# A change to a kernel

A Trainium2 kernel in raw Bass. Each change is traced through the code before it is run; then its result is given, and at the end why.

## The inputs

From the reference program:

~~~python
D_MODEL = 1024
BATCH = 1
SEQ = 512
DEPTH = 1
DEC_BATCH = 8
DEC_SEQ = 8
PAST_LEN = 2048
PAGE_SIZE = 128
N_HEADS = 8
HEAD_DIM = 128
HD_ATT = N_HEADS * HEAD_DIM
ATT_SCALE = HEAD_DIM ** -0.5
N_IDX_HEADS = 8
IDX_DIM = 64
IDX_SCALE = IDX_DIM ** -0.5 * N_IDX_HEADS ** -0.5
TOPK_MAX = 256
Q_BLOCK = 32
N_BUCKETS = 32
MAX_DISTANCE = 128
CHUNK = 128
SG_GROUPS = 8
SG_GROUP_DIM = 128
D_SG = SG_GROUPS * SG_GROUP_DIM
D_FF = 2816
CONV_W = 3
EPS = 1e-6
IN_SPLIT_SIZES = (HD_ATT, HD_ATT, HD_ATT, N_IDX_HEADS * IDX_DIM, N_IDX_HEADS, IDX_DIM, D_SG, D_SG, D_MODEL, D_MODEL)
W_IN_COLS = sum(IN_SPLIT_SIZES)
kernel_name = 'hybrid_dsa_gmlp_convffn_step'
_drawn_inputs = setup_inputs
def setup_inputs(seed: int = 0) -> dict:
    key = jax.random.key(seed)
    ks = jax.random.split(key, 24)
    f32 = jnp.float32
    n_pages = PAST_LEN // PAGE_SIZE
    n_used = DEC_BATCH * n_pages
    n_phys = n_used + n_used // 4
    def nrm(k, shape, scale=1.0):
        return jax.random.normal(k, shape, f32) * scale
    page_table = jax.random.permutation(ks[6], n_phys)[:n_used].reshape(DEC_BATCH, n_pages).astype(jnp.int32)
    return {
        'x_prompt': nrm(ks[0], (BATCH, SEQ, D_MODEL)),
        'x_sample': nrm(ks[1], (DEC_BATCH, DEC_SEQ, D_MODEL)),
        'cache_k': nrm(ks[2], (DEPTH, n_phys, PAGE_SIZE, N_HEADS, HEAD_DIM)),
        'cache_v': nrm(ks[3], (DEPTH, n_phys, PAGE_SIZE, N_HEADS, HEAD_DIM)),
        'cache_idx_k': nrm(ks[4], (DEPTH, n_phys, PAGE_SIZE, IDX_DIM)),
        'state_ffn_conv': nrm(ks[5], (DEPTH, DEC_BATCH, CONV_W - 1, 2 * D_FF)),
        'page_table': page_table,
        'rel_bias': nrm(ks[7], (N_BUCKETS, N_HEADS), 0.5),
        'norm_mix_g': 1.0 + nrm(ks[8], (DEPTH, D_MODEL), 0.05),
        'w_in': nrm(ks[9], (DEPTH, D_MODEL, W_IN_COLS), D_MODEL ** -0.5),
        'sg_norm_g': 1.0 + nrm(ks[10], (DEPTH, D_SG), 0.05),
        'sg_w_s': nrm(ks[11], (DEPTH, SG_GROUPS, CHUNK, CHUNK), CHUNK ** -0.5),
        'sg_b': 1.0 + nrm(ks[12], (DEPTH, SG_GROUPS, CHUNK), 0.05),
        'w_branch_a': nrm(ks[13], (DEPTH, HD_ATT, D_MODEL), HD_ATT ** -0.5),
        'w_branch_b': nrm(ks[14], (DEPTH, D_SG, D_MODEL), D_SG ** -0.5),
        'w_out': nrm(ks[15], (DEPTH, D_MODEL, D_MODEL), D_MODEL ** -0.5),
        'norm_ffn_g': 1.0 + nrm(ks[16], (DEPTH, D_MODEL), 0.05),
        'w_up': nrm(ks[17], (DEPTH, D_MODEL, 2 * D_FF), D_MODEL ** -0.5),
        'ffn_conv_w': nrm(ks[18], (DEPTH, CONV_W, 2 * D_FF), CONV_W ** -0.5),
        'ffn_conv_b': nrm(ks[19], (DEPTH, 2 * D_FF), 0.01),
        'w_down': nrm(ks[20], (DEPTH, D_FF, D_MODEL), D_FF ** -0.5),
        'norm_final_g': 1.0 + nrm(ks[21], (D_MODEL,), 0.05),
    }
def setup_inputs(seed=0):
    import zlib
    import numpy as np
    out = dict(_drawn_inputs(seed))
    spreads = {}
    factors = {'sg_b': 3.138, 'ffn_conv_b': 8.0}
    for name, (base, spread) in spreads.items():
        noise = np.random.default_rng([zlib.crc32(name.encode()), seed]).standard_normal(out[name].shape)
        drawn = base * np.exp(spread * noise) if base else spread * noise
        out[name] = jnp.asarray(drawn.astype(out[name].dtype))
    for name, factor in factors.items():
        out[name] = (out[name] * factor).astype(out[name].dtype)
    return out
~~~

## The kernel

This version passes the check below. Parts that the changes do not touch are left out, as marked.

~~~python
import math
from contextlib import ExitStack
import numpy as np
import concourse.bass as bass
from concourse import mybir
F32 = mybir.dt.float32
F32R = mybir.dt.float32r
I32 = mybir.dt.int32
ALU = mybir.AluOpType
ACT = mybir.ActivationFunctionType
AX_X = mybir.AxisListType.X
P = 128
D = 1024
KT = D // P
TP = 512
NB_, NS = 8, 8
TS = NB_ * NS
T = TP + TS
HALF = T // 2
R = 5
H, HD = 8, 128
IDX = 64
PAGE, NPAGES = 128, 16
PAST = PAGE * NPAGES
NKEY = PAST + NS
NPG = NPAGES + 1
NCOL = NPG * PAGE
HKEY = PAST // 2 + NS
FF = 2816
FB = FF // P
TOPK_P, TOPK_S = 128, 256
EPS = 1e-6
ATT_SCALE = HD ** -0.5
IDX_SCALE = IDX ** -0.5 * 8 ** -0.5
NEG = -float(2 ** 120)
MARK = -3.4028234663852886e38
ARENA = 16512
BIASW = 384
COL = dict(q=0, k=1024, v=2048, iq=3072, iw=3584, ik=3592, su=3656, sv=4680, ga=5704, gb=6728)
SP_OFF = [0, 128, 384, 768]
SP_COLS = 1280
_CONST = [('ident', 128), ('newcausal', 8), ('newblock', 64), ('caus', 128), ('bd', 64), ('rep', 64),
          ('swap', 128), ('dup', 128), ('selp', 512), ('selT', 256), ('hmask', 8), ('bucket', BIASW), ('lane', 8)]
KEPT = 6
# ... lines 45 to 48 left out
NCONST = _at
NKEPT = sum(w for _, w in _CONST[:KEPT])
def shape_constants():
    c = np.zeros((P, NCONST), np.float32)
    def put(name, a):
        o, w = COFF[name]
        a = np.asarray(a, np.float32).reshape(a.shape[0], -1)
        c[:a.shape[0], o:o + w] = a
# ... lines 57 to 74 left out
    put('newcausal', np.where(t[None, :] <= np.tile(t, 2 * NB_)[:, None], 0.0, NEG))
    b = np.repeat(np.arange(NB_), NS)
    put('newblock', np.tile(np.where(b[:, None] == b[None, :], 0.0, NEG), (2, 1)))
# ... lines 78 to 80 left out
    put('rep', (t[:, None] == np.tile(t, NB_)[None, :]).astype(np.float32))
# ... lines 82 to 87 left out
    put('lane', np.tile(2 * (i % 32)[:, None], (1, 8)))
    return c
def hybrid_kernel(nc, x_prompt, x_sample, cache_k, cache_v, cache_idx_k, state_ffn_conv, page_table, rel_bias,
# ... lines 91 to 95 left out
    bias_scr = nc.dram_tensor("bias_scratch", (P, H, BIASW), F32, kind="Internal").ap()
    mask_scr = nc.dram_tensor("mask_scratch", (TS, NCOL), F32, kind="Internal").ap()
    sv_scr = nc.dram_tensor("sv_scratch", (R, P, D), F32, kind="Internal").ap()
    side_scr = {k: nc.dram_tensor(f"{k}_scratch", (P, KT, T), F32, kind="Internal").ap() for k in ('ga', 'gb', 'su')}
    x_scr = [nc.dram_tensor(f"x_scratch{i}", (P, KT, T), F32, kind="Internal").ap() for i in range(2)]
    class Singles:
        def __init__(self, banks):
            self.banks, self.fills, self.slots = banks, 0, {}
        def add(self, *name):
            self.slots[name] = (self.fills, self.fills % self.banks, self.fills // self.banks)
            self.fills += 1
    class Pairs:
        def __init__(self):
            self.uses, self.at, self.slots = [0, 0], 0, {}
        def add(self, *name, at=None):
            at = self.at if at is None else at
            self.slots[name] = (at, self.uses[at])
            self.uses[at] += 1
            self.at = 1 - at
    single, pair = Singles(4), Pairs()
    def rows(*cs):
        return [('sv', c, r) for c in cs for r in range(R)]
    side = ([('ga', c) for c in range(8)] + [('gb', c) for c in range(4)] + rows(0, 1)
            + [('gb', c) for c in range(4, 8)] + [('su', c) for c in range(6)] + rows(2, 3)
            + [('su', c) for c in range(6, 8)])
    side_at, todo = {}, list(side)
    def steps(tile):
        return KT if tile[0] == 'sv' else 2 * KT
# ... lines 124 to 128 left out
    def quota(place):
        if place[0] == 'V':
            return 2 if place[3] % (4 if place[1] == 0 else 2) == 1 else 1
        if place[0] == 'K':
            return 4 + place[3]
        return {'start': 32, 'softmax': 16, 'end': 16}[place[0]]
# ... lines 135 to 173 left out
    single.add('s1n')
    pair.add('ssn', at=0)
    for c in range(8):
        pair.add('k', c)
    for r in range(R):
        for q in range(2):
            single.add('kt', r, q)
    for c in range(4):
        for r in range(R):
            pair.add('v', c, r)
    for r in range(4):
        single.add('pl', 0, r)
    for h in range(H + 1):
        if h < H:
            if h + 1 < H:
                for r in range(4):
                    single.add('pl', h + 1, r)
        if h:
            single.add('pv', h - 1)
        if h < H:
            for r in range(4):
                single.add('pt', h, r)
    for place in places:
        for tile, first, _ in part_at[place]:
            if first == 0:
                pair.add(*tile)
    for G in range(2):
        single.add('kl', G, NPAGES)
# ... lines 202 to 210 left out
    for c in range(8):
        pair.add('wa', c)
    single.add('w', 0)
    single.add('w', 1)
# ... lines 215 to 237 left out
    NW, NH = 3, 2
    chunks, slot_value, chunk_list = {}, [0] * NW, []
    def add_chunk(name, loads, last_tile):
        n = len(chunk_list)
        slot_value[n % NW] += 16 * loads
        chunks[name] = (n, slot_value[n % NW])
        chunk_list.append((name, last_tile))
# ... lines 245 to 263 left out
    DOWN = [(0, 0), (1, 0), (0, 1), (1, 1)] + [(c, kh) for c in range(2, 8) for kh in range(2)]
# ... lines 265 to 267 left out
    with ctx:
        def at(name, off, words, dt=F32, rows=P):
            return nc.alloc_sbuf_tensor_at(name, [rows, words], dt, offset=ARENA + 4 * off)
        def blocks(a, n):
            return a.rearrange("p (n c) -> p n c", n=n)
        BLK = KT * T
# ... lines 274 to 288 left out
        ST = at("ST", o_st, 120)
        VT = at("VT", o_vt, 200)
        ones = at("ones", o_ones, P)
        PTAB = at("PTAB", o_ptab, NB_ * NPAGES, I32, 1)
        CST = at("CST", o_cst, NCONST)
        NBr = blocks(at("NBr", o_nbr, 272)[:, :], 2)
        W = [at(f"W{i}", o_w + 2048 * i, 2048) for i in range(NW)]
        WL = [at(f"WL{i}", o_w + 2048 * i, 2048, F32R) for i in range(NW)]
        WH = [at(f"WH{i}", o_wh + 2048 * i, 2048, F32R) for i in range(NH)]
        R1 = at("R1", o_r1, 9728)
        R2 = at("R2", o_r2, 4608)
        SR = at("SR", o_sr, NCOL)
        R3 = at("R3", o_r3, 7424)
        RB = at("RB", o_rb, 2048)
        IKWT = blocks(at("IKWT", o_ikw, 360)[:, :], 5)
        IWS = blocks(at("IWS", o_ikw + 360, 40)[:, :], 5)
        KROW = at("KROW", o_ikw + 400, 32, I32)
        PROW = at("PROW", o_rb, 32, I32)
        class Act:
            def __init__(self, name, hi, lo, n=KT):
                self.whole = blocks(at(name, lo, n * T)[:, :], n)
                self.hi = blocks(at(name + "_hi", hi, n * T, F32R)[:, :], n)
                self.lo = blocks(at(name + "_lo", lo, n * T, F32R)[:, :], n)
            def hi_block(self, k):
                return self.hi[:, k, :]
            def lo_block(self, k):
                return self.lo[:, k, :]
            def whole_block(self, k):
                return self.whole[:, k, :]
# ... lines 318 to 322 left out
        GAT = blocks(at("GAT", o_xl, BLK)[:, :], KT)
        GBT = blocks(at("GBT", o_xh, BLK)[:, :], KT)
# ... lines 325 to 327 left out
        SQ = [blocks(at(f"SQ{i}", o, BLK)[:, :], KT) for i, o in enumerate((o_xh, o_r1, o_x))]
        YN = SQ[2]
        xT = [xT0, xT1, xT2]
        oaT, obT, mT = oa.whole, ob.whole, mg.whole
        NG = 18
        GA = [[at(f"G{i}{s}", o, 2 * T * n, d) for i, (o, n) in enumerate(((o_r1, NG), (o_xh, FB - NG)))]
              for s, d in (("", F32), ("_hilo", F32R))]
        o_conv = o_r1 + 2 * T * NG
        CV = at("CV", o_conv, 4752)
        RSF = at("RSF", o_conv + 4752, T)
        STH = at("STH", o_tmp, 1496)
        STG = at("STG", o_tmp, 2 * T)
        KNEW = blocks(STG[:, 128:640], H)
        stage = [STG[:, T * i:T * i + T] for i in range(2)]
        def gated(f, part):
            g, i = (0, f) if f < NG else (1, f - NG)
            return GA[1][g][:, 2 * T * i + T * part:2 * T * i + T * part + T]
        def gated_whole(f):
            g, i = (0, f) if f < NG else (1, f - NG)
            return GA[0][g][:, 2 * T * i + T:2 * T * i + 2 * T]
        def const(name, rows=P):
            o, w = COFF[name]
            return CST[0:rows, o:o + w]
        ident = const('ident')
        XL = blocks(R1[:, 0:5120], 5)
        BV = blocks(R1[:, 5120:8192], H)
        RBB = blocks(R1[0:32, 8192:9216], H)
        VR = blocks(R1[:, 9216:9472], 2)
        RBT = R1[0:32, 9472:9480]
        iqT = blocks(R2[:, 0:2304], 4)
        IKW = R2[:, 2304:2880]
        IKPAD = blocks(R2[:, 2880:3904], 2)
        MS = R3[:, 0:SP_COLS]
        IQB = blocks(R3[:, 1280:1792], 4)
        IQSW = blocks(R3[:, 1792:2048], 4)
        IKN = [R3[:, 2048 + 512 * i:2560 + 512 * i].rearrange("p (j a d) -> p j a d", j=4, a=2) for i in range(4)]
        IKT = [R3[:, 4096 + 512 * i:4608 + 512 * i] for i in range(2)]
        RL = [R3[:, 5120 + 512 * i:5632 + 512 * i] for i in range(2)]
        RL2 = [R3[:, 6144 + 512 * i:6656 + 512 * i] for i in range(2)]
        SWM = blocks(R3[:, 7168:7424], 4)
        IKNEW = blocks(ST[:, 0:32], 4)
        RLN = ST[:, 32:64]
        TMP32 = blocks(ST[:, 64:96], 4)
        IWC = ST[:, 96:100]
        MAX8P = ST[:, 100:108]
        M8 = ST[TS:P, 16:24]
        EDGE, ABOVE, EQUAL, ALLOWED, SECOND = (ST[:, i:i + 1] for i in range(5))
        RS = [SR[:, 0:T], RSF[:, :], RSF[:, :]]
        S, S1 = SR[:, 0:HKEY], SR[:, NCOL - HKEY:NCOL]
        MASK = SR[:, 0:NCOL - 1024]
        BEST, OTHER = STG[:, 640:896], STG[:, 896:1152]
        BT = blocks(RB[:, 0:2048], H)
        qT = blocks(R2[:, :], H)
        V = blocks(R1[:, 0:4096], 4)
        kT = blocks(R1[:, 4096:8704], H)
        Vn = R1[:, 8704:9728]
        MB = R3[:, 1280:2560]
        L = [R3[:, 2560 + 1280 * i:3840 + 1280 * i] for i in range(2)]
        PT = blocks(R3[:, 5120:7168], 4)
        KO = [R3[:, 5120 + 1024 * i:6144 + 1024 * i] for i in range(2)]
        ring = [R1[:, 1024 * i:1024 * i + 1024] for i in range(8)]
        LS = blocks(R2[:, 0:2 * NCOL], 2)
        OS = [blocks(R2[:, 256 * i:256 * i + 256], 2) for i in range(2)]
        MG = SR
        QN = blocks(R1[:, 8192:8704], H)
        NBd = [R2[:, 4352:4608], at("NBd1", o_ikw, 256)[:, :]]
        PTs = R3[:, 0:2 * NCOL].rearrange("p (g k c) -> p g k c", g=2, k=NPG)
        QB = R3[:, 4352:6400].rearrange("p (g h j c) -> p g h j c", g=2, h=H, j=4)
        kTn = blocks(R3[:, 6400:7424], H)
        KH = [R1[:, 2048 * i:2048 * i + 2048] for i in range(4)]
        KTB = [blocks(a, 2) for a in (RB[:, 0:2048], R3[:, 0:2048], R3[:, 2048:4096])]
        SV = blocks(R1[:, 4608:9728], 5)
        SG = R3[:, 0:1024]
        SB = blocks(R3[:, 1024:2048], 8)
        WS = blocks(R3[:, 2048:3072], 8)
        WT = blocks(R3[:, 3072:4096], 8)
        BD = blocks(R3[0:TS, 4096:4608], 8)
        TMPS = [SR[:, 576 * i:576 * i + 576] for i in range(2)]
        JUNK = SR[:, 1152:2176]
        HPb = [[CV[:, 594 * (2 * i + k):594 * (2 * i + k) + 594] for k in range(2)] for i in range(2)]
        CB = [[CV[:, 2376 + 592 * (2 * i + k):2968 + 592 * (2 * i + k)] for k in range(2)] for i in range(2)]
        SRAW = blocks(R1[:, 5760:6528], 6)
        STT_ = STH[:, 0:704]
        HCP = STH[:, 704:792]
        HCS = STH[:, 792:1496]
        CO = blocks(RB[:, 0:896], 7)
        YO = blocks(R1[:, 0:1024 * R], R)
        MX = [ST[:, 24 + 16 * i:28 + 16 * i] for i in range(2)]
        NM = [ST[:, 28 + 16 * i:32 + 16 * i] for i in range(2)]
        SU = [ST[:, 32 + 16 * i:36 + 16 * i] for i in range(2)]
        RC = [ST[:, 36 + 16 * i:40 + 16 * i] for i in range(2)]
        SS = ST[:, 60:65]
        PEAKS = blocks(ST[:, 112:118], 2)
        PS = ctx.enter_context(nc.psum_tensor("PS", [P, 8, 512], F32))
        sems = {}
        def S_(name):
            if name not in sems:
                sems[name] = ctx.enter_context(nc.semaphore(name))
            return sems[name]
# ... lines 427 to 435 left out
        def bank(*n):
            return PS[:, 4 + single.slots[n][1], :]
        def pbank(*n):
            return PS[:, 2 * pair.slots[n][0]:2 * pair.slots[n][0] + 2, :]
        def ptile(*n):
            return pbank(*n)[:, :, 0:HALF]
        def halves(a):
            return a.rearrange("p (a t) -> p a t", a=2)
        def filled(e, *n):
            if n in single.slots:
                e.wait_ge(single_filled, single.slots[n][0] + 1)
            else:
                at, use = pair.slots[n]
                e.wait_ge(pair_filled[at], use + 1)
        def drained(e, *n):
            if n in single.slots:
                e.wait_ge(single_drained[single.slots[n][1]], single.slots[n][2] + 1)
            else:
                at, use = pair.slots[n]
                e.wait_ge(pair_drained[at], use + 1)
        def claim(e, *n):
            if n in single.slots:
                _, k, use = single.slots[n]
                if use:
                    e.wait_ge(single_drained[k], use)
            else:
                k, use = pair.slots[n]
                if use:
                    e.wait_ge(pair_drained[k], use)
        def drains(*n):
            return single_drained[single.slots[n][1]] if n in single.slots else pair_drained[pair.slots[n][0]]
        def width(r):
            return P if r < 4 else TS
        def chunk_used(e, n):
            name, last_tile = chunk_list[n]
            if name[0] == 'dn' and name[2] == 0:
                e.wait_ge(S_("down_halves"), name[1] + 1)
            else:
                filled(e, *last_tile)
        def key_freed(e, G, n):
            if n >= 4:
                e.wait_ge(S_("k_transposed"), 32 * G + n - 3)
            elif G:
                e.wait_ge(S_("v_pages_used"), 64 * G - 6 + 2 * n)
            elif n == 2:
                filled(e, 'pv', H - 1)
                e.wait_ge(S_("v_stored"), 32)
        def page_freed(e, G, n):
            if n < 8:
                e.wait_ge(S_("k_transposed"), 32 * G + 29 + n // 2)
            else:
                e.wait_ge(S_("v_pages_used"), 64 * G + n - 7)
        def next_chunk(tile):
            n = chunk_of(tile)
            return chunk_list[n + NW][0] if chunk_list[n][1] == tile else None
        def chunk_of(tile):
            return chunks[(tile[0], tile[1])][0] if tile[0] == 'sv' else chunks[(tile[0], tile[1] // 2)][0]
        def chunk_words(name):
            return {'ikw': 72 * KT, 'dn': 11 * P}.get(name[0], 256 * KT)
        POOL_SPLITS = ('k', 'v')
# ... lines 496 to 500 left out
        def split_low(e, *name):
            n, c = chunks[name][0], chunk_words(name)
            e.wait_ge(S_("high_ready"), n + 1)
            e.tensor_tensor(WL[n % NW][:, 0:c], W[n % NW][:, 0:c], WH[n % NH][:, 0:c].bitcast(F32),
                            ALU.subtract).then_inc(low_count[name][0], 1)
        def down_splits(c):
            return (4 + c,) if c < 2 else (2 * c + 2, 2 * c + 3) if c < 7 else ()
# ... lines 508 to 522 left out
            def after(*tile):
                for n in first.get(tile, ()):
                    if n + 1 < len(chunk_list):
                        split(*chunk_list[n + 1][0])
            return after
        def page_id(e, b, kp):
            return e.value_load(PTAB[0:1, b * NPAGES + kp:b * NPAGES + kp + 1], min_val=0, max_val=n_phys - 1)
        def idx_pages(e, s, a):
            kc, p = s // 4, s % 4
            for j in range(4):
                v = page_id(e, 2 * p + a, 4 * kc + j)
                e.dma_start(IKN[s % 4][:, j, a, :], cache_idx_k[0, bass.ds(v, 1), :, :].rearrange("o p d -> (o p) d"))\
                    .then_inc(idx_in[a][s % 4], 16)
        def load_page(e, G, n):
            page_freed(e, G, n)
            v = page_id(e, 4 * G + n // 16, n % 16)
            e.dma_start(ring[(n + 4) % 8], cache_v[0, bass.ds(v, 1)].rearrange("o p h d -> (o p) (h d)"))\
                .then_inc(page_in[n % 8], 16)
        def load_keys(e, G, n):
            key_freed(e, G, n)
            kp, a = n // 2, n % 2
            e.indirect_dma_start(out=KH[(n + 2) % 4], out_offset=None,
                                 in_=cache_k[0].rearrange("n (k r) h d -> (n k) (r h d)", r=2),
                                 in_offset=bass.IndirectOffsetOnAxis(ap=KROW[:, 16 * G + kp:16 * G + kp + 1], axis=0),
                                 element_offset=2 * D * a).then_inc(key_in[n % 4], 16)
# ... lines 548 to 611 left out
            def side_loads(*place):
                for tile in side_at.get(place, ()):
                    name = next_chunk(tile)
                    if name:
                        load_chunk(name)
# ... lines 617 to 692 left out
        def _(pool):
            steps = [0]
            def link(ins):
                steps[0] += 1
                ins.then_inc(S_("pool_step"), 1)
                pool.wait_ge(S_("pool_step"), steps[0])
# ... lines 699 to 754 left out
            def bias_mask(h):
                for r in range(4):
                    if h:
                        drained(pool, 'pl', h - 1, r)
                    o = SP_OFF[r] + P * (r - 1)
                    if r > 1:
                        pool.tensor_scalar(MB[:, SP_OFF[r]:o], MS[:, SP_OFF[r]:o], BT[:, h, 0:1], None, ALU.add)
                    if r == 0:
                        last = pool.tensor_tensor(MB[:, 0:128], MS[:, 0:128], BT[:, h, 128:256], ALU.add)
                    else:
                        last = pool.tensor_tensor(MB[:, o:o + 256], MS[:, o:o + 256], BT[:, h, :], ALU.add)
                    last.then_inc(S_("bias_mask_ready"), 1)
# ... lines 767 to 777 left out
            pool.wait_ge(S_("k_stored1"), 32)
            filled(pool, 'pl', H - 1, 3)
            link(pool.tensor_copy(KNEW, kT[:, :, TP:T]))
            link(pool.tensor_copy(QN, qT[:, :, TP:T]))
            load_keys(pool, 0, 0)
            load_keys(pool, 0, 1)
            filled(pool, 'pv', H - 1)
            drained(pool, 'pv', H - 1)
            pool.memset(QB, 0.0).then_inc(S_("queries_cleared"), 1)
            load_keys(pool, 0, 2)
            load_keys(pool, 0, 3)
# ... lines 789 to 820 left out
            def squares_sum(i):
                for k in range(1, 7):
                    pool.wait_ge(S_("squares_act"), (0, 4, 12)[i] + k + 1)
                    pool.tensor_tensor(SQ[i][:, 0, :], SQ[i][:, 0, :], SQ[i][:, k, :], ALU.add)\
                        .then_inc(S_("squares_summed"), 1)
                    pool.wait_ge(S_("squares_summed"), 6 * i - 6 + k)
# ... lines 827 to 854 left out
        def _(pe):
            def done(ins, *n):
                ins.then_inc(single_filled if n in single.slots else pair_filled[pair.slots[n][0]], 1)
            def split(name, width, nk=KT):
                n = chunks[name][0]
                pe.wait_ge(*low_count[name])
                return (blocks(WH[n % NH][:, 0:nk * width], nk), blocks(WL[n % NW][:, 0:nk * width], nk))
            def products(out, wts, cols, x, k, n, tokens, first, last):
                hi, lo = wts
                pe.matmul(out, hi[:, k, cols], x.hi_block(n)[:, tokens], start=first, stop=False)
                pe.matmul(out, hi[:, k, cols], x.lo_block(n)[:, tokens], start=False, stop=False)
                return pe.matmul(out, lo[:, k, cols], x.hi_block(n)[:, tokens], start=False, stop=last)
            def project3(name, wts, cols, x, ready=None):
                claim(pe, *name)
                m = cols.stop - cols.start
                for a in range(2):
                    for k in range(KT):
                        if ready and a == 0:
                            ready(k)
                        last = products(ptile(*name)[0:m, a, :], wts, cols, x, k, k,
                                        slice(HALF * a, HALF * a + HALF), k == 0, k == KT - 1)
                done(last, *name)
            def column(c):
                return slice(P * (c % 2), P * (c % 2) + P)
            def rms_sum(i, k):
# ... lines 880 to 885 left out
                for a in range(2):
# ... lines 887 to 890 left out
                    if k == KT - 1:
                        done(last, 'rms', i, a)
            def row_tile(kind, c, r, first=0, last=KT):
                hi, lo = split((kind, c), 256)
                if first == 0:
                    claim(pe, kind, c, r)
                out, t = pbank(kind, c, r)[0:width(r), 0, 0:256], slice(P * r, P * r + width(r))
                for k in range(first, last):
                    pe.matmul(out, xn1.hi_block(k)[:, t], hi[:, k, :], start=(k == 0), stop=False)
                    pe.matmul(out, xn1.hi_block(k)[:, t], lo[:, k, :], start=False, stop=False)
                    end = pe.matmul(out, xn1.lo_block(k)[:, t], hi[:, k, :], start=False, stop=(k == KT - 1))
                if last == KT:
                    done(end, kind, c, r)
            def column_tile(kind, c, first=0, last=2 * KT):
                wts = split((kind, c // 2), 256)
                if first == 0:
                    claim(pe, kind, c)
                for n in range(first, last):
                    a, k = n // KT, n % KT
                    end = products(ptile(kind, c)[:, a, :], wts, column(c), xn1, k, k,
                                   slice(HALF * a, HALF * a + HALF), k == 0, k == KT - 1)
                if last == 2 * KT:
                    done(end, kind, c)
            def side_parts(*place):
                for tile, first, last in part_at[place]:
                    (row_tile if tile[0] == 'sv' else column_tile)(*tile, first, last)
            pe.wait_ge(S_("ident_in"), 16)
            for r in range(R):
                pe.wait_ge(S_(f"x_in{r}"), 16)
# ... lines 920 to 1021 left out
            def prompt_logits(h):
                for r in range(4):
                    claim(pe, 'pl', h, r)
                    done(pe.matmul(bank('pl', h, r)[:, 0:P * (r + 1)], qT[:, h, P * r:P * r + P],
                                   kT[:, h, 0:P * (r + 1)], start=True, stop=True), 'pl', h, r)
            for c in range(4):
                if c == 3:
                    prompt_logits(0)
                for r in range(R):
                    row_tile('v', c, r)
            drained(pe, 'v', 3, 4)
            for h in range(H + 1):
                if h < H:
                    if h + 1 < H:
                        prompt_logits(h + 1)
                if h:
                    drained(pe, 'pt', h - 1, 3)
                    claim(pe, 'pv', h - 1)
                    for s in range(4):
                        last = pe.matmul(bank('pv', h - 1)[:, P * s:TP], V[:, s, HD * (h - 1):HD * h],
                                         PT[:, s, P * s:TP], start=(s == 0), stop=(s == 3), skip_group_check=True)
                    done(last, 'pv', h - 1)
                if h < H:
                    for r in range(4):
                        pe.wait_ge(S_("probs_ready"), 4 * h + r + 1)
                        claim(pe, 'pt', h, r)
                        for s in range(r + 1):
                            last = pe.transpose(bank('pt', h, r)[:, P * s:P * s + P],
                                                L[h % 2][:, SP_OFF[r] + P * s:SP_OFF[r] + P * s + P], ident)
                        done(last, 'pt', h, r)
            side_parts('start')
            for G in range(2):
                if G == 0:
# ... lines 1055 to 1204 left out
        def _(act):
            def split_high(*name):
                n, value = chunks[name]
                act.wait_ge(weights_in[n % NW], value)
                if n >= NH:
                    chunk_used(act, n - NH)
                c = chunk_words(name)
                act.activation(WH[n % NH][:, 0:c], W[n % NW][:, 0:c], ACT.Copy).then_inc(S_("high_ready"), 1)
            def square(i, kind, c):
                if kind:
                    drained(act, kind, c)
                act.activation(SQ[i][:, c, :], xT[i][:, c, :], ACT.Square).then_inc(S_("squares_act"), 1)
            def root(i):
                drained(act, 'rms', i, 0)
                drained(act, 'rms', i, 1)
                act.activation(RS[i], RS[i], ACT.Sqrt).then_inc(S_("rms_root"), 1)
            def high(x, k, ready, value, signal):
                act.wait_ge(S_(ready), value)
                act.activation(x.hi_block(k), x.whole_block(k), ACT.Copy).then_inc(S_(signal), 1)
            after = split_after(split_high)
            def side_tile(*tile):
# ... lines 1226 to 1241 left out
            def sides(*place):
                for tile in side_at.get(place, ()):
                    side_tile(*tile)
            def query(c):
                after('q', c)
                filled(act, 'q', c)
                act.activation(halves(qT[:, c, :]), ptile('q', c), ACT.Copy, scale=ATT_SCALE).then_inc(drains('q', c), 1)
            for r in range(R):
                filled(act, 'x', r, 0)
                act.activation(xT0[:, 0:4, P * r:P * r + width(r)], blocks(bank('x', r, 0), 4)[:, :, 0:width(r)],
                               ACT.Copy).then_inc(drains('x', r, 0), 1)
            drained(act, 'x', R - 1, 0)
            for k in range(4):
# ... lines 1255 to 1257 left out
            for h in range(H):
                filled(act, 'bias', h)
                act.activation(BV[:, h, :], bank('bias', h)[:, 0:BIASW], ACT.Copy).then_inc(drains('bias', h), 1)
            for k in range(KT):
                high(xn1, k, "xn_whole", k + 1, "xn_high")
            for m in range(4):
                after('iq', m)
                filled(act, 'iq', m)
                act.activation(halves(iqT[:, m, :]), ptile('iq', m), ACT.Copy).then_inc(drains('iq', m), 1)
            after('ikw')
            filled(act, 'ikw')
            act.activation(halves(IKW[0:72, :]), ptile('ikw')[0:72], ACT.Copy).then_inc(drains('ikw'), 1)
            k = 0
            for r in range(1, 4):
# ... lines 1272 to 1278 left out
            for s in range(18):
                if s < 16:
                    filled(act, 't', s)
                    if s >= 2:
                        filled(act, 's1', s - 2)
                    act.activation(IKT[s % 2], bank('t', s), ACT.Copy).then_inc(drains('t', s), 1)
                if 1 <= s < 17:
                    filled(act, 's1', s - 1)
# ... lines 1287 to 1292 left out
                    act.activation(RL2[(s - 1) % 2], bank('s1', s - 1), ACT.Relu).then_inc(drains('s1', s - 1), 1)
                if s % 2 == 1 and s < 16:
                    query(s // 2)
            filled(act, 's1n')
            act.activation(RLN, bank('s1n')[:, 0:32], ACT.Relu).then_inc(drains('s1n'), 1)
            act.wait_ge(S_("bias_out"), 16)
            for c in range(8):
                after('k', c)
                filled(act, 'k', c)
                act.activation(halves(kT[:, c, :]), ptile('k', c), ACT.Copy).then_inc(drains('k', c), 1)
            for r in range(R):
                for q in range(2):
                    filled(act, 'kt', r, q)
                    if r >= 2 and q == 0:
                        act.wait_ge(S_(f"k_stored{r % 2}"), 16 * (r // 2))
                    act.activation(KO[r % 2][0:width(r), 512 * q:512 * q + 512], bank('kt', r, q)[0:width(r)],
                                   ACT.Copy).then_inc(drains('kt', r, q), 1)
            def prompt_exp(h):
                act.wait_ge(S_("max_ready"), h + 1)
                for r in range(4):
                    n, o = P * (r + 1), SP_OFF[r]
                    last = act.activation(L[h % 2][:, o:o + n], L[h % 2][:, o:o + n], ACT.Exp,
                                          bias=NM[h % 2][:, r:r + 1], accum_out=SU[h % 2][:, r:r + 1])
                last.then_inc(S_("exp_done"), 1)
            for c in range(4):
# ... lines 1318 to 1322 left out
                if c == 3:
                    after('v', 3, 0)
                    prompt_exp(0)
                for r in range(R):
                    if c < 3:
                        after('v', c, r)
                    filled(act, 'v', c, r)
                    dst = V[:, r, 256 * c:256 * c + 256] if r < 4 else Vn[0:TS, 256 * c:256 * c + 256]
                    act.activation(dst, pbank('v', c, r)[0:width(r), 0, 0:256], ACT.Copy).then_inc(drains('v', c, r), 1)
            for h in range(H + 1):
                if h:
                    filled(act, 'pv', h - 1)
                    if h == 1:
                        act.wait_ge(S_("x_out"), 16)
                    act.activation(oaT[:, h - 1, 0:TP], bank('pv', h - 1), ACT.Copy).then_inc(drains('pv', h - 1), 1)
                if h < H:
                    if h == 0:
                        act.wait_ge(S_("k_stored0"), 48)
                        act.wait_ge(S_("k_stored1"), 32)
                    for r in range(4):
                        filled(act, 'pt', h, r)
                        act.activation(PT[:, 0:r + 1, P * r:P * r + P], blocks(bank('pt', h, r), 4)[:, 0:r + 1, :],
                                       ACT.Copy).then_inc(drains('pt', h, r), 1)
                    if h + 1 < H:
                        prompt_exp(h + 1)
            act.wait_ge(S_("queries_cleared"), 1)
            for G in range(2):
                for bb in range(4):
                    for j in range(4):
                        t = TP + 32 * G + 8 * bb
                        last = act.activation(QB[32 * bb:32 * bb + 32, G, :, j, 8 * bb:8 * bb + 8],
                                              qT[32 * j:32 * j + 32, :, t:t + 8], ACT.Copy)
            last.then_inc(S_("sample_queries"), 1)
            act.wait_ge(S_("sample_mask"), 1)
            act.dma_start(mask_scr[:, 0:1024], MASK[0:TS, 0:1024]).then_inc(S_("mask_out"), 16)
            act.dma_start(mask_scr[:, 1024:NCOL], MASK[TS:P, :]).then_inc(S_("mask_out"), 16)
# ... lines 1359 to 1387 left out
            for g in range(8):
                act.activation(oa.hi_block(g), oa.whole_block(g), ACT.Copy).then_inc(S_("oa_high"), 1)
            sides('end')
            after('wa', 0)
# ... lines 1392 to 1412 left out
            def gated_high(f):
                act.wait_ge(S_("act_whole"), f + 1)
                act.activation(gated(f, 0), gated_whole(f), ACT.Copy).then_inc(S_("act_high"), 1)
            for f in range(FB):
                for k in range(2):
# ... lines 1418 to 1451 left out
        def _(dve):
            steps = [0]
            def link(ins):
                steps[0] += 1
                ins.then_inc(S_("dve_step"), 1)
                dve.wait_ge(S_("dve_step"), steps[0])
            def low(x, k, ready, value, signal):
                dve.wait_ge(S_(ready), value)
                dve.tensor_tensor(x.lo_block(k), x.whole_block(k), x.hi_block(k).bitcast(F32), ALU.subtract)\
                    .then_inc(S_(signal), 1)
            after = split_after(lambda *name: split_low(dve, *name) if name[0] not in POOL_SPLITS else None)
            def squares_low():
                for k in range(4, 8):
                    dve.tensor_tensor(SQ[0][:, k, :], xT0[:, k, :], xT0[:, k, :], ALU.mult)\
                        .then_inc(S_("squares_dve"), 1)
# ... lines 1467 to 1473 left out
                def whole(k):
                    dst = YN if i == 2 else (xn1, xn2)[i].whole
                    dve.scalar_tensor_tensor(dst[:, k, :], xT[i][:, k, :], VT[:, gcol + k:gcol + k + 1], RS[i],
                                             ALU.mult, ALU.mult).then_inc(S_("xn_whole"), 1)
# ... lines 1478 to 1525 left out
            def prompt_best(r):
                n, o = P * (r + 1), SP_OFF[r]
                for k in range(TOPK_P // 8):
                    link(dve.max(MAX8P, MS[:, o:o + n]))
                    link(dve.match_replace(MS[:, o:o + n], MAX8P, MS[:, o:o + n], MARK))
                dve.tensor_scalar(MS[:, o:o + n], MS[:, o:o + n], MARK, NEG, ALU.not_equal, ALU.mult)\
                    .then_inc(S_("prompt_mask"), 1)
# ... lines 1533 to 1565 left out
            for i in range(TOPK_S // 8):
# ... lines 1567 to 1570 left out
                else:
                    dve.max(eight, rest).then_inc(S_("best_lists"), 1)
            def sample_mask():
                both = STG[:, 640:1152]
                dve.wait_ge(S_("other_lists"), 32)
                link(dve.tensor_tensor(S1[:, 0:TOPK_S], BEST, backwards(OTHER), ALU.max))
                link(dve.tensor_reduce(EDGE, S1[:, 0:TOPK_S], AX_X, ALU.min))
                link(dve.tensor_scalar(S1[:, 0:2 * TOPK_S], both, EDGE, 0.0, ALU.is_gt, ALU.add, accum_out=ABOVE))
                link(dve.tensor_scalar(S1[:, 0:TOPK_S], OTHER, EDGE, 0.0, ALU.is_equal, ALU.add, accum_out=EQUAL))
                link(dve.scalar_tensor_tensor(ALLOWED, EQUAL, SECOND, ABOVE, ALU.mult, ALU.add))
                link(dve.tensor_scalar(ALLOWED, ALLOWED, -1.0, float(TOPK_S), ALU.mult, ALU.add))
                link(dve.tensor_scalar(S1, S, EDGE, None, ALU.is_equal))
                link(dve.tensor_tensor_scan(S1, S1, S, 0.0, ALU.add, ALU.bypass))
                link(dve.tensor_scalar(S1, S1, ALLOWED, None, ALU.is_le))
                link(dve.scalar_tensor_tensor(S1, S, EDGE, S1, ALU.is_equal, ALU.mult))
                link(dve.scalar_tensor_tensor(S1, S, EDGE, S1, ALU.is_gt, ALU.add))
                link(dve.tensor_scalar(M8, S1[TS:P, 1024:HKEY], 0.0, NEG, ALU.is_equal, ALU.mult))
                link(dve.tensor_scalar(MASK[:, 0:1024], S1[:, 0:1024], 0.0, NEG, ALU.is_equal, ALU.mult))
                dve.memset(MASK[TS:P, 1024 + TS:], NEG)
                dve.tensor_tensor(MASK[TS:P, 1024:1024 + TS].rearrange("p (b t) -> p b t", b=8),
                                  const('newblock')[TS:P, :].rearrange("p (b t) -> p b t", b=8),
                                  M8[:, None, :].broadcast_to([TS, 8, 8]), ALU.add).then_inc(S_("sample_mask"), 1)
            def prompt_max(h):
                for r in range(4):
                    n, o = P * (r + 1), SP_OFF[r]
                    dve.wait_ge(S_("bias_mask_ready"), 4 * h + r + 1)
                    filled(dve, 'pl', h, r)
                    dve.tensor_tensor_reduce(out=L[h % 2][:, o:o + n], in0=bank('pl', h, r)[:, 0:n], in1=MB[:, o:o + n],
                                             scale=1.0, scalar=MARK, op0=ALU.add, op1=ALU.max,
                                             accum_out=MX[h % 2][:, r:r + 1]).then_inc(drains('pl', h, r), 1)
                drained(dve, 'pl', h, 3)
                dve.tensor_scalar(NM[h % 2], MX[h % 2], -1.0, None, ALU.mult).then_inc(S_("max_ready"), 1)
            prompt_max(0)
            sample_mask()
            for h in range(H):
                dve.wait_ge(S_("exp_done"), h + 1)
                link(dve.reciprocal(RC[h % 2], SU[h % 2]))
# ... lines 1608 to 1615 left out
            def splits(*place):
                for tile in side_at.get(place, ()):
                    after(*tile)
            splits('start')
            for G in range(2):
                def logits(kp):
                    filled(dve, 'kl', G, kp)
                    for g in range(2):
                        out, mask = LS[:, g, P * kp:P * kp + P], MG[:, P * kp:P * kp + P]
                        here = bank('kl', G, kp)[:, P * g:P * g + P]
                        if kp >= NPAGES - 1:
                            mask = out
                        if kp < NPAGES:
                            out, here, mask = by_rest(out), blocks(here, 4), by_rest(mask)
                        last = dve.scalar_tensor_tensor(out, here, NBr[:, g, 0:1], mask, ALU.add, ALU.add)
                    last.then_inc(drains('kl', G, kp), 1)
                def transposed(kp):
                    for a in range(2):
                        n = 2 * kp + a
                        dve.wait_ge(key_in[n % 4], 16 * (8 * G + n // 4 + 1))
                        if n in (1, 2):
                            if G == 0:
                                filled(dve, 'pv', H - 1)
                            else:
                                filled(dve, 'o', 0, 3)
                        if n >= 3:
                            if n % 2 == 0:
                                filled(dve, 'kl', G, (n - 3) // 2)
                            else:
                                dve.wait_ge(S_("k_half_used"), 16 * G + (n - 3) // 2 + 1)
                        elif G and n == 0:
                            filled(dve, 'kl', 0, NPAGES - 1)
                        dve.transpose(KTB[n % 3], blocks(KH[(n + 2) % 4], 2))\
# ... lines 1649 to 1670 left out
                link(dve.tensor_reduce(MX[0][:, 0:2], PEAKS, AX_X, ALU.max))
                dve.tensor_scalar(NM[0][:, 0:2], MX[0][:, 0:2], -1.0, None, ALU.mult).then_inc(S_("sample_max"), 1)
                splits('softmax', G)
                dve.wait_ge(S_("sample_exp"), 2 * G + 2)
# ... lines 1675 to 1752 left out
            def residual(kind, x, back, c):
                filled(dve, kind, c)
                dve.wait_ge(S_(back), 16)
                dve.tensor_tensor(halves(x[:, c, :]), halves(x[:, c, :]), ptile(kind, c), ALU.add)\
                    .then_inc(drains(kind, c), 1)
# ... lines 1758 to 1767 left out
            def gated_low(f):
                dve.wait_ge(S_("act_high"), f + 1)
                dve.tensor_tensor(gated(f, 1), gated_whole(f), gated(f, 0).bitcast(F32), ALU.subtract)\
                    .then_inc(S_("act_ready"), 1)
            for f in range(FB):
# ... lines 1773 to 1785 left out
                dve.tensor_tensor(a[:, 0:TP], cg[:, 0:TP], cv[:, 0:TP], ALU.mult)
                dve.tensor_tensor(blocks(a[:, TP:T], 8), window(cg), window(cv), ALU.mult).then_inc(S_("act_whole"), 1)
                if f:
                    gated_low(f - 1)
# ... lines 1790 to 1811 left out
def backwards(a):
    n = a.shape[-1]
    return bass.AP(a.tensor, a.offset + n - 1, [a.ap[0], [-1, n]])
def by_rest(a):
    return a.rearrange("p (k r) -> p r k", r=4)
def window(c):
    return bass.AP(c.tensor, c.offset + 514, [c.ap[0], [10, 8], [1, 8]])
_INS = ['x_prompt', 'x_sample', 'cache_k', 'cache_v', 'cache_idx_k', 'state_ffn_conv', 'page_table', 'rel_bias',
        'norm_mix_g', 'w_in', 'sg_norm_g', 'sg_w_s', 'sg_b', 'w_branch_a', 'w_branch_b', 'w_out', 'norm_ffn_g',
        'w_up', 'ffn_conv_w', 'ffn_conv_b', 'w_down', 'norm_final_g']
_OUTS = [(1, TP, D), (NB_, NS, D), (1, 1, TP, H, HD), (1, 1, TP, H, HD), (1, 1, TP, IDX), (1, 1, 2, 2 * FF),
         (1, NB_, NS, H, HD), (1, NB_, NS, H, HD), (1, NB_, NS, IDX), (1, NB_, 2, 2 * FF), (1, NB_, NS, D)]
def kernel(**inputs):
# ... lines 1825 to 1828 left out
    for name in _INS:
        a = np.ascontiguousarray(inputs[name])
        arrays[f"in_{name}"] = a
        args.append(nc.dram_tensor(f"in_{name}", a.shape, mybir.dt.from_np(a.dtype), kind="ExternalInput").ap())
    c = shape_constants()
    arrays["in_consts"] = c
    args.append(nc.dram_tensor("in_consts", c.shape, F32, kind="ExternalInput").ap())
    for i, shape in enumerate(_OUTS):
        args.append(nc.dram_tensor(f"out_{i}", shape, F32, kind="ExternalOutput").ap())
# ... lines 1838 to 1841 left out
~~~

## The check

Each version is built for the chip and then run in the instruction-level simulator with its race detector on. The run must end, and the outputs must be finite and agree with the reference within bounds. A version can fail by a data race, a semaphore race, a deadlock, NaN or inf, wrong values, a read of memory that it has not written, or a refusal by the build. The simulator fills memory that was never written with NaN and refuses most reads of bytes that still belong to an earlier tile.

## Change 1, to the kernel above

~~~diff
--- before.py
+++ after.py
@@ -188,11 +188,6 @@
             if h + 1 < H:
                 for r in range(4):
                     single.add('pl', h + 1, r)
-        if h:
-            single.add('pv', h - 1)
-        if h < H:
-            for r in range(4):
-                single.add('pt', h, r)
     for place in places:
         for tile, first, _ in part_at[place]:
             if first == 0:
@@ -439,6 +434,8 @@
             return PS[:, 2 * pair.slots[n][0]:2 * pair.slots[n][0] + 2, :]
         def ptile(*n):
             return pbank(*n)[:, :, 0:HALF]
+        TURNED = [PS[:, 0, 0:128], PS[:, 0, 128:384], PS[:, 1, 0:384], PS[:, 2, :]]
+        HEAD_OUT = PS[:, 3, :]
         def halves(a):
             return a.rearrange("p (a t) -> p a t", a=2)
         def filled(e, *n):
@@ -478,7 +475,7 @@
             elif G:
                 e.wait_ge(S_("v_pages_used"), 64 * G - 6 + 2 * n)
             elif n == 2:
-                filled(e, 'pv', H - 1)
+                e.wait_ge(S_("head_made"), H)
                 e.wait_ge(S_("v_stored"), 32)
         def page_freed(e, G, n):
             if n < 8:
@@ -781,8 +778,8 @@
             link(pool.tensor_copy(QN, qT[:, :, TP:T]))
             load_keys(pool, 0, 0)
             load_keys(pool, 0, 1)
-            filled(pool, 'pv', H - 1)
-            drained(pool, 'pv', H - 1)
+            pool.wait_ge(S_("head_made"), H)
+            pool.wait_ge(S_("head_out"), H)
             pool.memset(QB, 0.0).then_inc(S_("queries_cleared"), 1)
             load_keys(pool, 0, 2)
             load_keys(pool, 0, 3)
@@ -901,6 +898,7 @@
                     end = pe.matmul(out, xn1.lo_block(k)[:, t], hi[:, k, :], start=False, stop=(k == KT - 1))
                 if last == KT:
                     done(end, kind, c, r)
+            side_first = {pair.slots[tile][0]: tile for tile in side[1::-1]}
             def column_tile(kind, c, first=0, last=2 * KT):
                 wts = split((kind, c // 2), 256)
                 if first == 0:
@@ -913,6 +911,8 @@
                     done(end, kind, c)
             def side_parts(*place):
                 for tile, first, last in part_at[place]:
+                    if tile == side_first[1] and first == 0:
+                        pe.wait_ge(S_("head_out"), H)
                     (row_tile if tile[0] == 'sv' else column_tile)(*tile, first, last)
             pe.wait_ge(S_("ident_in"), 16)
             for r in range(R):
@@ -1030,25 +1030,26 @@
                 for r in range(R):
                     row_tile('v', c, r)
             drained(pe, 'v', 3, 4)
+            drained(pe, 'v', 3, 3)
             for h in range(H + 1):
                 if h < H:
                     if h + 1 < H:
                         prompt_logits(h + 1)
                 if h:
-                    drained(pe, 'pt', h - 1, 3)
-                    claim(pe, 'pv', h - 1)
+                    pe.wait_ge(S_("turned_out"), 4 * h)
+                    if h > 1:
+                        pe.wait_ge(S_("head_out"), h - 1)
                     for s in range(4):
-                        last = pe.matmul(bank('pv', h - 1)[:, P * s:TP], V[:, s, HD * (h - 1):HD * h],
+                        last = pe.matmul(HEAD_OUT[:, P * s:TP], V[:, s, HD * (h - 1):HD * h],
                                          PT[:, s, P * s:TP], start=(s == 0), stop=(s == 3), skip_group_check=True)
-                    done(last, 'pv', h - 1)
+                    last.then_inc(S_("head_made"), 1)
                 if h < H:
                     for r in range(4):
                         pe.wait_ge(S_("probs_ready"), 4 * h + r + 1)
-                        claim(pe, 'pt', h, r)
                         for s in range(r + 1):
-                            last = pe.transpose(bank('pt', h, r)[:, P * s:P * s + P],
+                            last = pe.transpose(TURNED[r][:, P * s:P * s + P],
                                                 L[h % 2][:, SP_OFF[r] + P * s:SP_OFF[r] + P * s + P], ident)
-                        done(last, 'pt', h, r)
+                        last.then_inc(S_("turned"), 1)
             side_parts('start')
             for G in range(2):
                 if G == 0:
@@ -1308,9 +1309,9 @@
                     act.activation(KO[r % 2][0:width(r), 512 * q:512 * q + 512], bank('kt', r, q)[0:width(r)],
                                    ACT.Copy).then_inc(drains('kt', r, q), 1)
             def prompt_exp(h):
-                act.wait_ge(S_("max_ready"), h + 1)
                 for r in range(4):
                     n, o = P * (r + 1), SP_OFF[r]
+                    act.wait_ge(S_("max_ready"), 4 * h + r + 1)
                     last = act.activation(L[h % 2][:, o:o + n], L[h % 2][:, o:o + n], ACT.Exp,
                                           bias=NM[h % 2][:, r:r + 1], accum_out=SU[h % 2][:, r:r + 1])
                 last.then_inc(S_("exp_done"), 1)
@@ -1331,20 +1332,20 @@
                     act.activation(dst, pbank('v', c, r)[0:width(r), 0, 0:256], ACT.Copy).then_inc(drains('v', c, r), 1)
             for h in range(H + 1):
                 if h:
-                    filled(act, 'pv', h - 1)
+                    act.wait_ge(S_("head_made"), h)
                     if h == 1:
                         act.wait_ge(S_("x_out"), 16)
-                    act.activation(oaT[:, h - 1, 0:TP], bank('pv', h - 1), ACT.Copy).then_inc(drains('pv', h - 1), 1)
+                    act.activation(oaT[:, h - 1, 0:TP], HEAD_OUT, ACT.Copy).then_inc(S_("head_out"), 1)
                 if h < H:
                     if h == 0:
                         act.wait_ge(S_("k_stored0"), 48)
                         act.wait_ge(S_("k_stored1"), 32)
                     for r in range(4):
-                        filled(act, 'pt', h, r)
-                        act.activation(PT[:, 0:r + 1, P * r:P * r + P], blocks(bank('pt', h, r), 4)[:, 0:r + 1, :],
-                                       ACT.Copy).then_inc(drains('pt', h, r), 1)
-                    if h + 1 < H:
-                        prompt_exp(h + 1)
+                        act.wait_ge(S_("turned"), 4 * h + r + 1)
+                        act.activation(PT[:, 0:r + 1, P * r:P * r + P], blocks(TURNED[r], r + 1),
+                                       ACT.Copy).then_inc(S_("turned_out"), 1)
+                if h + 1 < H:
+                    prompt_exp(h + 1)
             act.wait_ge(S_("queries_cleared"), 1)
             for G in range(2):
                 for bb in range(4):
@@ -1590,6 +1591,10 @@
                 dve.tensor_tensor(MASK[TS:P, 1024:1024 + TS].rearrange("p (b t) -> p b t", b=8),
                                   const('newblock')[TS:P, :].rearrange("p (b t) -> p b t", b=8),
                                   M8[:, None, :].broadcast_to([TS, 8, 8]), ALU.add).then_inc(S_("sample_mask"), 1)
+            def negated(h, r):
+                drained(dve, 'pl', h, r)
+                dve.tensor_scalar(NM[h % 2][:, r:r + 1], MX[h % 2][:, r:r + 1], -1.0, None, ALU.mult)\
+                    .then_inc(S_("max_ready"), 1)
             def prompt_max(h):
                 for r in range(4):
                     n, o = P * (r + 1), SP_OFF[r]
@@ -1598,10 +1603,11 @@
                     dve.tensor_tensor_reduce(out=L[h % 2][:, o:o + n], in0=bank('pl', h, r)[:, 0:n], in1=MB[:, o:o + n],
                                              scale=1.0, scalar=MARK, op0=ALU.add, op1=ALU.max,
                                              accum_out=MX[h % 2][:, r:r + 1]).then_inc(drains('pl', h, r), 1)
-                drained(dve, 'pl', h, 3)
-                dve.tensor_scalar(NM[h % 2], MX[h % 2], -1.0, None, ALU.mult).then_inc(S_("max_ready"), 1)
+                    if r:
+                        negated(h, r - 1)
+                negated(h, 3)
+            sample_mask()
             prompt_max(0)
-            sample_mask()
             for h in range(H):
                 dve.wait_ge(S_("exp_done"), h + 1)
                 link(dve.reciprocal(RC[h % 2], SU[h % 2]))
@@ -1635,7 +1641,7 @@
                         dve.wait_ge(key_in[n % 4], 16 * (8 * G + n // 4 + 1))
                         if n in (1, 2):
                             if G == 0:
-                                filled(dve, 'pv', H - 1)
+                                dve.wait_ge(S_("head_made"), H)
                             else:
                                 filled(dve, 'o', 0, 3)
                         if n >= 3:
~~~

### Trace

1. The hunks, in order.
- a. 'pv' and 'pt' leave the single ring; only 'pl' rotates through banks 4 to 7 in the prompt loop.
- b. `TURNED` = bank 0 cols 0:128, bank 0 cols 128:384, bank 1 cols 0:384, bank 2 whole; `HEAD_OUT` = bank 3.
- c. `key_freed` n == 2 and the pool wait on `head_made` >= 8; the pool also on `head_out` >= 8.
- d. `side_first`, and a PE wait `head_out` >= 8 before the first side tile of pair 1.
- e. PE loop: added `drained(pe, 'v', 3, 3)`; the pv matmuls wait `turned_out` >= 4h and `head_out` >= h-1; the transposes lose `claim` and increment `turned`.
- f. `prompt_exp` waits `max_ready` per r; ACT copies out of `HEAD_OUT` and `TURNED[r]`.
- g. DVE: `negated(h, r)` per column; `sample_mask()` moves before `prompt_max(0)`; `transposed` waits `head_made`.

2. Shapes. `TURNED[r]` has 128, 256, 384, 512 columns, so `blocks(TURNED[r], r + 1)` is [128, r+1, 128], matching `PT[:, 0:r + 1, P*r:P*r+P]`. Each transpose writes 128 fp32 columns inside one bank. All operands are fp32 in PSUM, written by PE and read by ACT, which is legal.

3. Are banks 0 to 3 free on entry? `pbank` maps pair 0 to banks 0-1 and pair 1 to banks 2-3. `Pairs.add` alternates, so ('v',3,3) and ('v',3,4) are the last users of the two pairs. PE runs `drained(pe, 'v', 3, 4)` and `drained(pe, 'v', 3, 3)` before the loop, which covers both.

4. Reuse across heads. At h = 1 the pv group waits `turned_out` >= 4, all four copies of head 0, and the head 1 transposes follow it on PE. At h = 4 the wait is 16; at h = 8 it is 32, the total ACT produces. `HEAD_OUT` at h = 2 waits `head_out` >= 1, at h = 8 >= 7. `PT` is overwritten by ACT in iteration h after `act.wait_ge(S_("head_made"), h)`, so the matmuls reading it have completed. The pv group has `start=(s == 0)` over all 512 columns of bank 3 and nothing else writes that bank in between. These reuses are ordered.

5. Within one head: do r = 0 and r = 1 meet in bank 0? Facts for h = 0:
- PE, r = 0: `pe.wait_ge(S_("probs_ready"), 1)`, one transpose into `PS[:, 0, 0:128]`, then `turned` = 1.
- ACT, r = 0: after the `k_stored` waits, `act.wait_ge(S_("turned"), 1)`, then reads `PS[:, 0, 0:128]` on all 128 partitions and increments `turned_out` to 1.
- PE, r = 1: `pe.wait_ge(S_("probs_ready"), 2)`, then two transposes into `PS[:, 0, 128:256]` and `PS[:, 0, 256:384]` on all 128 partitions.

The only PE wait between the r = 0 and r = 1 transposes is `probs_ready`. The earlier `turned_out` wait is 4h, which is 0 copies of the current head. In the old code r = 0 and r = 1 were consecutive fills of a four-bank ring, so different banks, each behind `claim(pe, 'pt', h, r)`; that claim is removed.

6. Can `probs_ready` carry the order? Its increments lie in the omitted DVE lines 1608 to 1615. The printed DVE lines before them wait `exp_done` >= h+1 and the reciprocal. `prompt_exp(h)` stands on ACT before the copies of head h, so `exp_done` says nothing of those copies. `turned_out` is a new name and no DVE hunk waits on it. The omitted lines are unchanged by the diff and can no longer name 'pt' slots. In the other direction, ACT's r = 0 read waits only `turned` >= 4h+1, not 4h+2, so it is not behind the r = 1 writes. For h = 4 the values are `turned` >= 17 against `probs_ready` >= 18; for h = 7, 29 against 30. The gap is the same on all eight heads.

7. What the shared bank means. The Trainium skill, "PSUM — Partial Sum Buffer", states that two engines on one bank and quadrant at once raise a collision error even at disjoint columns, that colliding readers mostly get wrong data, and that guarding must be by bank, not by address. The ACT read of columns 0:128 and the PE writes of columns 128:384 cover all four quadrants of bank 0 with no semaphore between them. ACT is released by the very increment after which PE proceeds to r = 1, so the two also tend to overlap in time. This is an unordered PSUM bank conflict. r = 2 and r = 3 sit alone in banks 1 and 2 and have no such neighbour.

8. The shortened ring. 'pl' (h+1, r) now falls on the bank of 'pl' (h, r). `claim` waits for DVE's `tensor_tensor_reduce` of head h to drain it; that needs `bias_mask_ready` 4h+r+1 from the pool, which needs 'pl' (h-1, r) drained. The chain points backwards in h, so no cycle arises among the printed lines. The place of `prompt_max(h + 1)` in the DVE loop is left out.

9. `max_ready`. `negated` increments four times a head, in the order r = 0..3, giving 4h+r+1, equal to the ACT wait. `drained(dve, 'pl', h, r)` orders the read of `MX` column r after the reduce that wrote it. ACT's in-place exp on `L[:, o:o+n]` follows that reduce through the same chain, and ranges 0:128, 128:384, 384:768, 768:1280 are disjoint from what DVE writes next. `MX[0]` is `ST[:, 24:28]`, `NM[0]` 28:32, per-column accesses disjoint.

10. The swap of `sample_mask()` and `prompt_max(0)`. `sample_mask` touches `ST` columns 0:5 and `M8` at 16:24, apart from `MX`/`NM`. It waits `other_lists` >= 32, whose producer is left out; the DVE work feeding it precedes both calls in either order. Its last two instructions write `MASK` in `SR`, and the reduce after them writes `L` in `R3` and `MX`, a different region. ACT's `prompt_exp(0)` starts later but depends on nothing that DVE needs from it first.

11. Side tiles. `side[1::-1]` is ('ga',1), ('ga',0), consecutive pair fills if added in that order, so keys 0 and 1 both exist; the building of `part_at` is left out. The pair 0 tile writes banks 0-1 after PE waited `turned_out` >= 32 at h = 8. The pair 1 tile writes banks 2-3 after `head_out` >= 8. The replaced `filled`/`drained` waits on ('pv', 7) map to `head_made` 8 and `head_out` 8, the final counts.

12. Weighing. Counts, shapes and cross-head reuse close on printed waits, and no deadlock or semaphore ambiguity shows. One fault stays: bank 0 is written by the r = 1 transposes while ACT's copy of `TURNED[0]` is unordered against them, on every head, first at h = 0. It holds as a missing order on every schedule. The remaining doubt is only whether a detector working at bank granularity flags disjoint columns, and the check lists bank conflicts as races. The forecast is a data race on PSUM bank 0.

Verdict before the run: it fails with a data race (chance of passing: 14 in 100).

### Result

The version failed with a data race.

~~~text
PsumBankConflict: PSUM bank conflict (core 0): Activation READ(PS) and the earlier PE WRITE(PS) both use PSUM bank 0, partitions 0-31, and nothing orders them: the earlier instruction is PE instruction #1748 and engine Activation is only synchronized with PE instructions through #1746.
Prior Instruction I-6920 :  PE Matmult out=[dt.float32@PS_set+256:[[4096, 128], [1, 128]]] in=[dt.float32@CST_53_set:[[1880, 128], [1, 128]], dt.float32@R3_66_set+2816:[[7424, 128], [1, 128]]] start_tensor_calc=True stop_tensor_calc=True is_transpose=True tile_size=(128, 128) tile_position=(0, 0)  update:S[turned]++1
Current Instruction I-17610 : ACT Activation wait:S[turned]>=1 out=[dt.float32@R3_66_set+5120:[[7424, 128], [1, 128]]] in=[dt.float32@PS_set:[[4096, 128], [1, 128]], 0, 1, 0] func=ActivationFunctionType.Copy  update:S[turned_out]++1
~~~

## Trying a fix

Steps 5 to 7 found it: ACT's read waits `turned` >= 1, the r = 0 transpose, while PE's write at `PS_set+256` is r = 1's second, also in bank 0. PE can wait for `turned_out` 4h+1 before r = 1; no spare bank exists.

~~~diff
--- before.py
+++ after.py
@@ -1047,4 +1047,6 @@
                     for r in range(4):
                         pe.wait_ge(S_("probs_ready"), 4 * h + r + 1)
+                        if r == 1:
+                            pe.wait_ge(S_("turned_out"), 4 * h + 1)
                         for s in range(r + 1):
                             last = pe.transpose(TURNED[r][:, P * s:P * s + P],
~~~

ACT's r = 0 copy now ends before PE writes bank 0 again, and the next head's r = 0 stays behind `turned_out` >= 4h + 4. That copy needs only the r = 0 transpose and earlier work, so no cycle forms; later increments of `turned_out` follow the wait. The failing run had already passed `sample_mask` and `prompt_max(0)`. A second fault in later heads or at the side tiles remains possible, but the printed waits cover them. Chance of passing: 88 in 100.

The patched version passed the check.

The run confirms that this patch clears the conflict and that the rest of the change passes with it, though the patched version was not run on a chip. It cures the fault: the r = 1 transposes follow ACT's r = 0 copy. The patch gives up overlap of that copy with these writes and, by queue order, with the r = 2 and r = 3 transposes. For the side tiles, the try's last remark also rested on left-out lines, among them those that build `part_at`.

## Why change 1 failed

The rule is in the message and in the Trainium skill, "PSUM — Partial Sum Buffer": two engines on one bank and quadrant collide even at different addresses. Before the change, each 'pt' tile had its own ring bank behind `claim(pe, 'pt', h, r)`. A chip would be harmed whenever the accesses overlap: that page reports error status 1004 and mostly wrong read data (not run on a chip).

The trace in hindsight. Steps 5 to 7 decided it, and they hold. One remark of step 12 is false: the check as printed does not list bank conflicts among its faults, and only the result shows that one counts as a data race.

Step 6 inferred that the left-out increments of `probs_ready` carry no order from ACT's copies; the conflict agrees with that for head 0. Steps 8, 10 and 11 rested partly on left-out lines. The patched version keeps those hunks and passes, so no fault of theirs shows in the simulator, though no run tested them alone. The doubt of step 12 is settled: the detector flags disjoint columns of one bank. The trace named no second fault, and the run showed none.

To carry over. When a change packs two PSUM tiles into one bank at disjoint columns, check that any two accesses to that bank by different engines among TensorE, ScalarE and VectorE, reads and writes alike, are ordered by semaphores where they share a quadrant, whichever columns they touch.
